# A change to a kernel

A Trainium2 kernel in Tile. Each change is traced through the code before it is run; then its result is given, and at the end why.

## The inputs

From the reference program:

~~~python
D_MODEL = 2048
BATCH = 1
SEQ = 256
DEPTH = 1
MIX_WIDTH = D_MODEL
POOL_WIDTH = MIX_WIDTH // 2
POOL_WINDOWS = (2, 4, 8, 16)
POOL_GROUP = POOL_WIDTH // len(POOL_WINDOWS)
ATTN_WIDTH = MIX_WIDTH - POOL_WIDTH
HEAD_DIM = 128
N_HEADS = ATTN_WIDTH // HEAD_DIM
DILATED_PATTERNS = ((128, 1), (512, 4), (2048, 16))
MAX_WINDOW = max(w for w, _ in DILATED_PATTERNS)
Q_BLOCK = 128
IN_WIDTH = POOL_WIDTH + 3 * ATTN_WIDTH
D_FF = 4 * D_MODEL
NORM_EPS = 1e-6
kernel_name = "hybrid_pool_dilated_attn_block"
_drawn_inputs = setup_inputs
def setup_inputs(seed: int = 0) -> dict:
    key = jax.random.key(seed)
    ks = jax.random.split(key, 12)
    f32 = jnp.float32
    x = jax.random.normal(ks[0], (BATCH, SEQ, D_MODEL), f32)
    norm_mix_g = 1.0 + 0.05 * jax.random.normal(ks[1], (DEPTH, D_MODEL), f32)
    w_in = jax.random.normal(ks[2], (DEPTH, D_MODEL, IN_WIDTH), f32) * D_MODEL ** -0.5
    pool_w = jax.random.normal(ks[3], (DEPTH, len(POOL_WINDOWS), POOL_GROUP, POOL_GROUP), f32) * POOL_GROUP ** -0.5
    pool_scale = 1.0 + 0.1 * jax.random.normal(ks[4], (DEPTH, POOL_WIDTH), f32)
    pool_out_norm_g = 1.0 + 0.05 * jax.random.normal(ks[5], (DEPTH, POOL_WIDTH), f32)
    attn_out_norm_g = 1.0 + 0.05 * jax.random.normal(ks[6], (DEPTH, ATTN_WIDTH), f32)
    w_out = jax.random.normal(ks[7], (DEPTH, MIX_WIDTH, D_MODEL), f32) * MIX_WIDTH ** -0.5
    norm_mlp_g = 1.0 + 0.05 * jax.random.normal(ks[8], (DEPTH, D_MODEL), f32)
    w_up = jax.random.normal(ks[9], (DEPTH, D_MODEL, D_FF), f32) * D_MODEL ** -0.5
    w_down = jax.random.normal(ks[10], (DEPTH, D_FF, D_MODEL), f32) * D_FF ** -0.5
    norm_final_g = 1.0 + 0.05 * jax.random.normal(ks[11], (D_MODEL,), f32)
    return {"x": x, "norm_mix_g": norm_mix_g, "w_in": w_in, "pool_w": pool_w,
            "pool_scale": pool_scale, "pool_out_norm_g": pool_out_norm_g,
            "attn_out_norm_g": attn_out_norm_g, "w_out": w_out, "norm_mlp_g": norm_mlp_g,
            "w_up": w_up, "w_down": w_down, "norm_final_g": norm_final_g}
def setup_inputs(seed=0):
    import zlib
    import numpy as np
    out = dict(_drawn_inputs(seed))
    spreads = {}
    factors = {}
    for name, (base, spread) in spreads.items():
        noise = np.random.default_rng([zlib.crc32(name.encode()), seed]).standard_normal(out[name].shape)
        drawn = base * np.exp(spread * noise) if base else spread * noise
        out[name] = __import__('jax').numpy.asarray(drawn.astype(out[name].dtype))
    for name, factor in factors.items():
        out[name] = (out[name] * factor).astype(out[name].dtype)
    return out
~~~

## The kernel

This version passes the check below.

~~~python
from contextlib import ExitStack
import concourse.bass as bass
import concourse.tile as tile
from concourse import mybir
from concourse._compat import with_exitstack
F32 = mybir.dt.float32
F32R = mybir.dt.float32r
AF = mybir.ActivationFunctionType
OP = mybir.AluOpType
AX = mybir.AxisListType
P = 128
S = 256
TT = S // P
D = 2048
KT = D // P
POOL = 1024
HD = 128
GROUPS = 4
GW = POOL // GROUPS
DFF = 8192
CA = 512
CB = 256
EPS = 1e-6
SCALE = HD ** -0.5
AHEAD = 4
RAW_AHEAD = 3
@with_exitstack
def hybrid_block(ctx: ExitStack, tc: tile.TileContext, xT, x, w_v, w_qkp, w_out, w_up, w_down,
                 pool_w, pool_scale, g_mix, g_cat, g_mlp, g_final, ident_in, negdist_in, lncount_in, out):
    nc = tc.nc
    ctx.enter_context(tc.manual_schedule())
    const = ctx.enter_context(tc.tile_pool(name="const", bufs=1))
    big = ctx.enter_context(tc.tile_pool(name="big", bufs=1))
    wraw = ctx.enter_context(tc.tile_pool(name="wraw", bufs=RAW_AHEAD + 1))
    wsplit = ctx.enter_context(tc.tile_pool(name="wsplit", bufs=AHEAD + 1))
    work = ctx.enter_context(tc.tile_pool(name="work", bufs=2))
    small = ctx.enter_context(tc.tile_pool(name="small", bufs=2))
    ps_acc = ctx.enter_context(tc.tile_pool(name="ps_acc", bufs=2, space=bass.MemoryType.PSUM))
    ps_tp = ctx.enter_context(tc.tile_pool(name="ps_tp", bufs=2, space=bass.MemoryType.PSUM))
    ps_at = ctx.enter_context(tc.tile_pool(name="ps_at", bufs=1, space=bass.MemoryType.PSUM))
    st = {}
    warm = const.tile([P, 1], F32, name="warm")
    nc.vector.memset(warm, 1.0)
    nc.scalar.activation(warm, warm, AF.Sqrt)
    gmix = const.tile([P, KT], F32, name="gmix")
    nc.scalar.dma_start(gmix, g_mix)
    h_op = big.tile([P, KT, 2, S], F32R, name="h_op", tag="setA")
    x_in = big.tile([P, 2, KT * S], F32, name="x_in", tag="setB")
    xt = x_in[:, 0].rearrange("p (k s) -> p k s", k=KT)
    xrows = x_in[:, 1].rearrange("p (t d) -> p t d", t=TT)
    def put(op, kt, src, gain):
        nc.scalar.activation(op[:, kt, 0], src, AF.Copy, scale=gain)
        nc.vector.scalar_tensor_tensor(op[:, kt, 1], src, gain, op[:, kt, 0].bitcast(F32),
                                       op0=OP.mult, op1=OP.subtract)
    def rsqrt_mean(ssq, n, name):
        m = small.tile([P, TT], F32, name=name + "_m", tag="rs_m")
        nc.vector.tensor_scalar(m, ssq, 1.0 / n, EPS, op0=OP.mult, op1=OP.add)
        s = small.tile([P, TT], F32, name=name + "_s", tag="rs_s")
        nc.scalar.activation(s, m, AF.Sqrt)
        r0 = small.tile([P, TT], F32, name=name + "_r0", tag="rs_r0")
        nc.vector.reciprocal(r0, s)
        t = small.tile([P, TT], F32, name=name + "_t", tag="rs_t")
        nc.vector.tensor_tensor(t, r0, r0, op=OP.mult)
        nc.vector.tensor_tensor(t, t, m, op=OP.mult)
        nc.vector.tensor_scalar(t, t, -0.5, 1.5, op0=OP.mult, op1=OP.add)
        r = const.tile([P, TT], F32, name=name)
        nc.vector.tensor_tensor(r, r0, t, op=OP.mult)
        return r
    order = []
    raws, splits, accs, tasks = {}, {}, {}, {}
    def load(t, pieces=1):
        if t >= len(order):
            return
        raws[t] = wraw.tile([P, 2048], F32, name="raw")
        n = 2048 // pieces
        for i in range(pieces):
            nc.sync.dma_start(raws[t][:, i * n:(i + 1) * n], order[t]["w"][:, i * n:(i + 1) * n])
    def split(s, pieces=1):
        t, half = divmod(s, 2)
        if t >= len(order):
            return
        src = raws[t][:, half * 1024:(half + 1) * 1024]
        hi = wsplit.tile([P, 1024], F32R, name="w_hi")
        lo = wsplit.tile([P, 1024], F32R, name="w_lo")
        splits[s] = (hi, lo)
        n = 1024 // pieces
        for i in range(pieces):
            c = slice(i * n, (i + 1) * n)
            nc.scalar.activation(hi[:, c], src[:, c], AF.Copy)
            nc.vector.tensor_tensor(lo[:, c], src[:, c], hi[:, c].bitcast(F32), op=OP.subtract)
    def products(s):
        t, half = divmod(s, 2)
        o = order[t]
        if half == 0 and o["first"]:
            accs[o["key"]] = ps_acc.tile([P, 2, 512], F32, name="acc")
        acc = accs[o["key"]]
        op = o["operand"]()
        hi, lo = splits.pop(s)
        kts = o["kts"]
        kts = kts[half * len(kts) // 2:(half + 1) * len(kts) // 2]
        for i, kt in enumerate(kts):
            first = o["first"] and half == 0 and i == 0
            last = o["last"] and half == 1 and i == len(kts) - 1
            if o["form"] == "A":
                c = slice(i * CA, (i + 1) * CA)
                for tt in range(TT):
                    q = slice(tt * P, (tt + 1) * P)
                    nc.tensor.matmul(acc[:, tt], op[:, kt, 0, q], hi[:, c], start=first, stop=False)
                    nc.tensor.matmul(acc[:, tt], op[:, kt, 0, q], lo[:, c], start=False, stop=False)
                    nc.tensor.matmul(acc[:, tt], op[:, kt, 1, q], hi[:, c], start=False, stop=last)
            else:
                for b in range(2):
                    c = slice(i * CB + b * P, i * CB + (b + 1) * P)
                    nc.tensor.matmul(acc[:, b], hi[:, c], op[:, kt].rearrange("p a s -> p (a s)"),
                                     start=first, stop=False)
                    nc.tensor.matmul(acc[:, b, S:], lo[:, c], op[:, kt, 0], start=False, stop=last)
    def add_a(w, key, kqs, operand, end):
        for n, kq in enumerate(kqs):
            order.append(dict(form="A", w=w(kq), kts=[kq * 4 + i for i in range(4)], key=key, first=n == 0,
                              last=n == len(kqs) - 1, operand=operand, end=end if n == len(kqs) - 1 else None))
    def add_b(w, key, operand, end):
        for n in range(2):
            order.append(dict(form="B", w=w(n), kts=[n * 8 + i for i in range(8)], key=key, first=n == 0,
                              last=n == 1, operand=operand, end=end if n == 1 else None))
    def at(step, f, *a):
        tasks.setdefault(step, []).append((f, a))
    def joined(key):
        acc = accs.pop(key)
        cross = work.tile([P, 2, S], F32, name="cross", tag="cross")
        nc.scalar.activation(cross, acc[:, :, S:], AF.Copy)
        z = work.tile([P, 2, S], F32, name="z", tag="z")
        nc.vector.tensor_tensor(z, acc[:, :, :S], cross, op=OP.add)
        return z
    def stat_x(tt):
        if tt == 0:
            st["ssx"] = const.tile([P, TT], F32, name="ssx")
        t = xrows[:, tt]
        nc.scalar.activation(t, t, AF.Square, accum_out=st["ssx"][:, tt:tt + 1])
    def norm_x():
        st["rx"] = rsqrt_mean(st["ssx"], D, "rx")
    def spread_rx():
        p = ps_tp.tile([P, S], F32, name="tp")
        for tt in range(TT):
            nc.tensor.transpose(p[:, tt * P:(tt + 1) * P], st["rx"][:, tt:tt + 1].to_broadcast([P, P]), ident)
        st["rrow"] = const.tile([P, S], F32, name="rrow")
        nc.vector.tensor_copy(st["rrow"], p)
    def scaled(key):
        z = joined(key)
        nc.vector.tensor_tensor(z, z, st["rrow"][:, None, :].to_broadcast([P, 2, S]), op=OP.mult)
        return z
    def evac_qk(step, key):
        z = scaled(key)
        t = work.tile([P, 2, 2, S], F32R, name=key[0] + "T", tag=key[0] + "T", bufs=2 if key[0] == "q" else 1)
        st[key] = t
        nc.scalar.activation(t[:, :, 0], z, AF.Copy)
        nc.vector.tensor_tensor(t[:, :, 1], z, t[:, :, 0].bitcast(F32), op=OP.subtract)
        if key[0] == "k":
            for i in range(2):
                h = key[1] * 2 + i
                b = step + 2 + 3 * i
                at(b, scores, h)
                at(b + 3, turn_p, h)
                at(b + 5, weigh, h)
            if key[1] == 3:
                at(step + 11, square_sums, "attn")
    def evac_v(step, key):
        acc = accs.pop(key)
        t = big.tile([P, TT, 2, CA], F32R, name="v_parts", tag="v%d" % key[1])
        st[key] = t
        for tt in range(TT):
            r = st["rx"][:, tt:tt + 1]
            nc.scalar.activation(t[:, tt, 0], acc[:, tt], AF.Copy, scale=r)
            nc.vector.scalar_tensor_tensor(t[:, tt, 1], acc[:, tt], r, t[:, tt, 0].bitcast(F32),
                                           op0=OP.mult, op1=OP.subtract)
    def scores(h):
        q, k = st["q", h // 2][:, h % 2], st["k", h // 2][:, h % 2]
        bias = work.tile([P, 384], F32, name="bias", tag="bias", bufs=1)
        nc.vector.scalar_tensor_tensor(bias, negdist, 2.0 ** -(h + 1), lncount, op0=OP.mult, op1=OP.add)
        p = ps_at.tile([P, 384], F32, name="sc", tag="sc")
        for qs, n, c in ((slice(P, 2 * P), S, slice(0, S)), (slice(0, P), P, slice(S, S + P))):
            nc.tensor.matmul(p[:, c], q[:, 0, qs], k[:, 0, :n], start=True, stop=False)
            nc.tensor.matmul(p[:, c], q[:, 0, qs], k[:, 1, :n], start=False, stop=False)
            nc.tensor.matmul(p[:, c], q[:, 1, qs], k[:, 0, :n], start=False, stop=True)
        s = work.tile([P, 384], F32, name="s", tag="s", bufs=1)
        nc.vector.scalar_tensor_tensor(s, p, SCALE, bias, op0=OP.mult, op1=OP.add)
        m = small.tile([P, TT], F32, name="m", tag="m")
        nc.vector.tensor_reduce(m[:, 1:2], s[:, :S], axis=AX.X, op=OP.max, negate=True)
        nc.vector.tensor_reduce(m[:, 0:1], s[:, S:], axis=AX.X, op=OP.max, negate=True)
        den = small.tile([P, TT], F32, name="den", tag="den")
        e = work.tile([P, 384], F32, name="e", tag="e")
        nc.scalar.activation(e[:, :S], s[:, :S], AF.Exp, bias=m[:, 1:2], accum_out=den[:, 1:2])
        nc.scalar.activation(e[:, S:], s[:, S:], AF.Exp, bias=m[:, 0:1], accum_out=den[:, 0:1])
        rden = small.tile([P, TT], F32, name="rden", tag="rden")
        nc.vector.reciprocal(rden, den)
        nc.vector.tensor_scalar(e[:, :S], e[:, :S], rden[:, 1:2], None, op0=OP.mult)
        nc.vector.tensor_scalar(e[:, S:], e[:, S:], rden[:, 0:1], None, op0=OP.mult)
        st["e", h] = e
    def turn_p(h):
        e = st.pop(("e", h))
        p = ps_tp.tile([P, 384], F32, name="tp")
        for to, of in ((0, 2), (1, 0), (2, 1)):
            nc.tensor.transpose(p[:, to * P:(to + 1) * P], e[:, of * P:(of + 1) * P], ident)
        eT = work.tile([P, 2, 384], F32R, name="eT", tag="eT", bufs=1)
        nc.scalar.activation(eT[:, 0], p, AF.Copy)
        nc.vector.tensor_tensor(eT[:, 1], p, eT[:, 0].bitcast(F32), op=OP.subtract)
        st["eT", h] = eT
    def weigh(h):
        eT = st.pop(("eT", h))
        v = st["v", h // 4]
        c = slice(h % 4 * HD, (h % 4 + 1) * HD)
        p = ps_at.tile([P, S], F32, name="pv", tag="pv")
        for kt, o, e in ((0, slice(0, S), slice(0, S)), (1, slice(P, S), slice(S, S + P))):
            nc.tensor.matmul(p[:, o], v[:, kt, 0, c], eT[:, 0, e], start=kt == 0, stop=False)
            nc.tensor.matmul(p[:, o], v[:, kt, 0, c], eT[:, 1, e], start=False, stop=False)
            nc.tensor.matmul(p[:, o], v[:, kt, 1, c], eT[:, 0, e], start=False, stop=kt == 1)
        put(y_op(), 8 + h, p, gcat[:, 8 + h:9 + h])
        squares("attn", p, 1.0, h == 0)
    def y_op():
        if "y" not in st:
            st["y"] = big.tile([P, KT, 2, S], F32R, name="y_op", tag="setB")
        return st["y"]
    def squares(name, src, scale, first):
        if first:
            st["sq", name] = const.tile([P, S], F32, name="sq_" + name)
            nc.scalar.activation(st["sq", name], src, AF.Square, scale=scale)
        else:
            t = work.tile([P, S], F32, name="sqt", tag="sqt", bufs=1)
            nc.scalar.activation(t, src, AF.Square, scale=scale)
            nc.gpsimd.tensor_tensor(st["sq", name], st["sq", name], t, op=OP.add)
    def square_sums(name):
        p = ps_tp.tile([P, TT], F32, name="tp")
        for tt in range(TT):
            nc.tensor.matmul(p[:, tt:tt + 1], st["sq", name][:, tt * P:(tt + 1) * P], ones, start=True, stop=True)
        st["r", name] = rsqrt_mean(p, POOL, "r_" + name)
    def evac_pool(step, key):
        g = key[1]
        a = u = scaled(key)
        w = 1
        for n in range(g + 1):
            b = work.tile([P, 2, S], F32, name="win", tag="cross")
            nc.vector.tensor_tensor(b[:, :, w:], a[:, :, w:], a[:, :, :S - w], op=OP.add)
            nc.vector.tensor_copy(b[:, :, :w], a[:, :, :w])
            a, w = b, 2 * w
        nc.vector.tensor_tensor(a[:, :, :w], a[:, :, :w], rpos[:, None, :w].to_broadcast([P, 2, w]), op=OP.mult)
        nc.vector.tensor_scalar(a[:, :, w:], a[:, :, w:], 1.0 / w, None, op0=OP.mult)
        nc.vector.tensor_tensor(a, a, u, op=OP.subtract)
        d = work.tile([P, 2, 2, S], F32R, name="d", tag="qT")
        nc.scalar.activation(d[:, :, 0], a, AF.Copy)
        nc.vector.tensor_tensor(d[:, :, 1], a, d[:, :, 0].bitcast(F32), op=OP.subtract)
        def mix():
            p = ps_at.tile([P, 2, S], F32, name="sc", tag="sc")
            for b in range(2):
                for k in range(2):
                    c = slice((g * 2 + k) * GW + b * P, (g * 2 + k) * GW + (b + 1) * P)
                    w_hi, w_lo = (part[:, c] for part in st["pw"])
                    nc.tensor.matmul(p[:, b], w_hi, d[:, k, 0], start=k == 0, stop=False)
                    nc.tensor.matmul(p[:, b], w_hi, d[:, k, 1], start=False, stop=False)
                    nc.tensor.matmul(p[:, b], w_lo, d[:, k, 0], start=False, stop=k == 1)
            for b in range(2):
                n = g * 2 + b
                put(y_op(), n, p[:, b], gpool[:, n:n + 1])
                squares("pool", p[:, b], psc[:, n:n + 1], n == 0)
        at(step + 4, mix)
        if g == GROUPS - 1:
            at(step + 7, square_sums, "pool")
    def h_operand():
        return h_op
    def pair(kind, n, base, f):
        add_b(lambda i: w_qkp[base + n, i], (kind, n), h_operand, f)
    for half in range(2):
        add_a(lambda kq, half=half: w_v[half, kq], ("v", half), range(4), h_operand, evac_v)
        for n in (2 * half, 2 * half + 1):
            pair("q", n, 4, evac_qk)
            pair("k", n, 8, evac_qk)
    for n in range(GROUPS):
        pair("p", n, 0, evac_pool)
    def load_rows():
        st["xr"] = [big.tile([P, D], F32, name="xr", tag="v%d" % tt) for tt in range(TT)]
        for tt in range(TT):
            nc.sync.dma_start(st["xr"][tt], x[tt * P:(tt + 1) * P, :])
    def evac_out(step, key):
        name, c = key
        acc = accs.pop(key)
        xr = st["xr"]
        cols = slice(c * CA, (c + 1) * CA)
        for tt in range(TT):
            nc.vector.scalar_tensor_tensor(xr[tt][:, cols], acc[:, tt], st["r", name][:, tt:tt + 1], xr[tt][:, cols],
                                           op0=OP.mult, op1=OP.add)
        if name == "attn":
            return
        if c == 0:
            st["x1"] = big.tile([P, KT, 2, S], F32R, name="x1_op", tag="setA")
        x1 = st["x1"]
        def turn(i):
            p = ps_tp.tile([P, 2, S], F32, name="tp")
            for b in range(2):
                k = c * 4 + 2 * i + b
                for tt in range(TT):
                    nc.tensor.transpose(p[:, b, tt * P:(tt + 1) * P], xr[tt][:, k * P:(k + 1) * P], ident)
            for b in range(2):
                k = c * 4 + 2 * i + b
                put(x1, k, p[:, b], gmlp[:, k:k + 1])
        at(step + 1, turn, 0)
        at(step + 1, turn, 1)
        at(step + 2, row_squares, "ss1", c)
        if c == 3:
            at(step + 6, norm_x1)
    def row_squares(name, c):
        if name not in st:
            st[name] = const.tile([P, TT, 4], F32, name=name)
        for tt in range(TT):
            junk = work.tile([P, CA], F32, name="junk", tag="cross")
            nc.scalar.activation(junk, st["xr"][tt][:, c * CA:(c + 1) * CA], AF.Square,
                                 accum_out=st[name][:, tt, c:c + 1])
    def row_norm(name):
        ss = small.tile([P, TT], F32, name=name + "_t", tag="ssf")
        nc.vector.tensor_reduce(ss, st[name], axis=AX.X, op=OP.add)
        return rsqrt_mean(ss, D, name + "_r")
    def norm_x1():
        r = row_norm("ss1")
        st["r1sq"] = const.tile([P, TT], F32, name="r1sq")
        nc.vector.tensor_tensor(st["r1sq"], r, r, op=OP.mult)
    n_in = 2 * len(order)
    for name, kqs in (("attn", (2, 3)), ("pool", (0, 1))):
        for c in range(4):
            add_a(lambda kq, c=c: w_out[c, kq], (name, c), kqs, y_op, evac_out)
    def evac_up(step, key):
        b, c = key[1:]
        if c == 0:
            st["act", b] = big.tile([P, KT, 2, S], F32R, name="act", tag="setB")
        act = st["act", b]
        z = joined(key)
        nc.vector.scalar_tensor_tensor(z, z, 0.0, z, op0=OP.max, op1=OP.mult)
        k = slice(2 * c, 2 * c + 2)
        nc.scalar.activation(act[:, k, 0], z, AF.Copy)
        nc.vector.tensor_tensor(act[:, k, 1], z, act[:, k, 0].bitcast(F32), op=OP.subtract)
    def evac_down(step, key):
        b, c = key[1:]
        acc = accs.pop(key)
        xr = st["xr"]
        cols = slice(c * CA, (c + 1) * CA)
        for tt in range(TT):
            nc.vector.scalar_tensor_tensor(xr[tt][:, cols], acc[:, tt], st["r1sq"][:, tt:tt + 1], xr[tt][:, cols],
                                           op0=OP.mult, op1=OP.add)
        if b == 3:
            row_squares("ss2", c)
            for tt in range(TT):
                nc.vector.tensor_tensor(xr[tt][:, cols], xr[tt][:, cols], st["gfin"][:, cols], op=OP.mult)
    for b in range(4):
        for c in range(8):
            add_b(lambda i, b=b, c=c: w_up[b * 8 + c, i], ("u", b, c), lambda: st["x1"], evac_up)
        for c in range(4):
            add_a(lambda kq, b=b, c=c: w_down[b, c, kq], ("d", b, c), range(4), lambda b=b: st["act", b], evac_down)
    def load_xT(k0, n):
        nc.sync.dma_start(xt[:, k0:k0 + n], xT[:, k0:k0 + n, :])
    def load_x(tt):
        nc.sync.dma_start(xrows[:, tt], x[tt * P:(tt + 1) * P, :])
    def put_xT(k0, n):
        for k in range(k0, k0 + n):
            put(h_op, k, xt[:, k], gmix[:, k:k + 1])
    load_xT(0, 2)
    load(0, pieces=4)
    load_xT(2, 2)
    load_xT(4, 4)
    load(1, pieces=2)
    load_xT(8, 4)
    load(2)
    load_xT(12, 4)
    load(3)
    load_x(0)
    put_xT(0, 1)
    split(0, pieces=2)
    put_xT(1, 3)
    split(1, pieces=2)
    put_xT(4, 4)
    split(2)
    split(3)
    put_xT(8, 4)
    at(0, put_xT, 12, 4)
    at(0, load_x, 1)
    at(3, stat_x, 0)
    at(5, stat_x, 1)
    at(5, norm_x)
    at(10, spread_rx)
    ident = const.tile([P, P], F32, name="ident")
    nc.gpsimd.dma_start(ident, ident_in)
    gcat = const.tile([P, KT], F32, name="gcat")
    nc.gpsimd.dma_start(gcat, g_cat)
    gmlp = const.tile([P, KT], F32, name="gmlp")
    nc.gpsimd.dma_start(gmlp, g_mlp)
    psc = const.tile([P, 8], F32, name="psc")
    nc.gpsimd.dma_start(psc, pool_scale)
    negdist = const.tile([P, 384], F32, name="negdist")
    nc.gpsimd.dma_start(negdist, negdist_in)
    lncount = const.tile([P, 384], F32, name="lncount")
    nc.gpsimd.dma_start(lncount, lncount_in)
    ones = const.tile([P, 1], F32, name="ones")
    nc.gpsimd.memset(ones, 1.0)
    rpos = const.tile([P, 16], F32, name="rpos")
    for n in range(16):
        nc.gpsimd.memset(rpos[:, n:n + 1], 1.0 / (n + 1))
    gpool = const.tile([P, 8], F32, name="gpool")
    nc.gpsimd.tensor_tensor(gpool, gcat[:, :8], psc, op=OP.mult)
    def load_pool_w():
        st["pw_raw"] = wraw.tile([P, 2048], F32, name="raw")
        nc.sync.dma_start(st["pw_raw"], pool_w)
    def split_pool_w():
        hi = big.tile([P, 2048], F32R, name="pw_hi", tag="late0")
        lo = big.tile([P, 2048], F32R, name="pw_lo", tag="late1")
        st["pw"] = hi, lo
        raw = st["pw_raw"]
        nc.scalar.activation(hi, raw, AF.Copy)
        nc.vector.tensor_tensor(lo, raw, hi.bitcast(F32), op=OP.subtract)
    def load_final():
        st["gfin"] = big.tile([P, D], F32, name="gfin", tag="late0")
        nc.gpsimd.dma_start(st["gfin"], g_final.to_broadcast([P, D]))
    at(30, load_pool_w)
    at(36, split_pool_w)
    at(n_in - 2, load_rows)
    at(n_in + 60, load_final)
    n_steps = 2 * len(order)
    for s in range(n_steps):
        split(s + AHEAD)
        if s % 2 == 0:
            load(s // 2 + RAW_AHEAD + 1)
        products(s)
        t, half = divmod(s, 2)
        if half == 1 and order[t]["end"]:
            order[t]["end"](s, order[t]["key"])
        for f, a in tasks.pop(s, ()):
            f(*a)
    for s in sorted(tasks):
        for f, a in tasks[s]:
            f(*a)
    xr = st["xr"]
    rf = row_norm("ss2")
    o = big.tile([P, D], F32, name="o", tag="late1")
    for tt in range(TT):
        for i in range(2):
            cols = slice(i * (D // 2), (i + 1) * (D // 2))
            dst = o[:, cols] if tt == 0 else xr[tt][:, cols]
            if i:
                nc.scalar.activation(dst, xr[tt][:, cols], AF.Copy, scale=rf[:, tt:tt + 1])
            else:
                nc.vector.tensor_scalar(dst, xr[tt][:, cols], rf[:, tt:tt + 1], None, op0=OP.mult)
            nc.sync.dma_start(out[tt * P:(tt + 1) * P, cols], dst)
def kernel(x, norm_mix_g, w_in, pool_w, pool_scale, pool_out_norm_g, attn_out_norm_g, w_out, norm_mlp_g,
           w_up, w_down, norm_final_g):
    import numpy as np
    import concourse.bacc as bacc
    from concourse.bass_utils import run_bass_kernel_spmd
    def tiles(w, k, c):
        rows, cols = w.shape
        return np.ascontiguousarray(
            w.reshape(rows // D, KT // k, k, P, cols // c, c).transpose(0, 4, 1, 3, 2, 5)
        ).reshape(rows // D, cols // c, KT // k, P, k * c)
    def columns(g):
        return np.ascontiguousarray(g.reshape(-1, P).T)
    i = np.arange(P)[:, None]
    dist = np.concatenate([P + i - np.arange(S)[None], i - np.arange(P)[None]], axis=1)
    count = (dist <= 128) * 1 + (dist % 4 == 0) + (dist % 16 == 0)
    count = np.where(dist >= 0, count, 0)
    lncount = np.where(count > 0, np.log(np.maximum(count, 1)), -1e30).astype(np.float32)
    x2 = np.asarray(x).reshape(S, D)
    w_in2 = np.asarray(w_in)[0]
    arrays = {
        "xT": np.ascontiguousarray(x2.T.reshape(KT, P, S).transpose(1, 0, 2)),
        "x": np.ascontiguousarray(x2),
        "w_v": tiles(w_in2[:, 3072:], 4, CA)[0],
        "w_qkp": tiles(w_in2[:, :3072], 8, CB)[0],
        "w_out": tiles(np.asarray(w_out)[0], 4, CA)[0],
        "w_up": tiles(np.asarray(w_up)[0], 8, CB)[0],
        "w_down": tiles(np.asarray(w_down)[0], 4, CA),
        "pool_w": np.ascontiguousarray(
            np.asarray(pool_w)[0].reshape(GROUPS, 2, P, GW).transpose(2, 0, 1, 3)).reshape(P, GROUPS * 2 * GW),
        "pool_scale": columns(np.asarray(pool_scale)[0]),
        "g_mix": columns(np.asarray(norm_mix_g)[0]),
        "g_cat": columns(np.concatenate([np.asarray(pool_out_norm_g)[0], np.asarray(attn_out_norm_g)[0]])),
        "g_mlp": columns(np.asarray(norm_mlp_g)[0]),
        "g_final": np.ascontiguousarray(np.asarray(norm_final_g).reshape(1, D)),
        "ident_in": np.eye(P, dtype=np.float32),
        "negdist_in": (-dist).astype(np.float32),
        "lncount_in": lncount,
    }
    nc = bacc.Bacc("TRN2", target_bir_lowering=False, num_devices=1)
    args = {n: nc.dram_tensor(n + "_dram", a.shape, mybir.dt.from_np(a.dtype), kind="ExternalInput").ap()
            for n, a in arrays.items()}
    out = nc.dram_tensor("out_dram", (S, D), F32, kind="ExternalOutput").ap()
    with tile.TileContext(nc) as tc:
        hybrid_block(tc, out=out, **args)
    r = run_bass_kernel_spmd(nc, [{n + "_dram": a for n, a in arrays.items()}], core_ids=[0])
    return r.results[0]["out_dram"].reshape(1, S, D)
~~~

## The check

Each version is built for the chip and then run in the instruction-level simulator with its race detector on. The run must end, and the outputs must be finite and agree with the reference within bounds. A version can fail by a data race, a semaphore race, a deadlock, NaN or inf, wrong values, a read of memory that it has not written, or a refusal by the build. The simulator fills memory that was never written with NaN and refuses most reads of bytes that still belong to an earlier tile. Tile gives a tile its slot at its first write; tiles of one tag take their slots in the order in which the code first writes them, while other ready work may be reordered; a deadlock over slots is found when the kernel is built.

## Change 1, to the kernel above

~~~diff
--- before.py
+++ after.py
@@ -138,6 +138,8 @@
         nc.scalar.activation(t, t, AF.Square, accum_out=st["ssx"][:, tt:tt + 1])
     def norm_x():
         st["rx"] = rsqrt_mean(st["ssx"], D, "rx")
+        st["rq"] = const.tile([P, TT], F32, name="rq")
+        nc.vector.tensor_scalar(st["rq"], st["rx"], SCALE, None, op0=OP.mult)
     def spread_rx():
         p = ps_tp.tile([P, S], F32, name="tp")
         for tt in range(TT):
@@ -149,7 +151,7 @@
         nc.vector.tensor_tensor(z, z, st["rrow"][:, None, :].to_broadcast([P, 2, S]), op=OP.mult)
         return z
     def evac_qk(step, key):
-        z = scaled(key)
+        z = scaled(key) if key[0] == "k" else joined(key)
         t = work.tile([P, 2, 2, S], F32R, name=key[0] + "T", tag=key[0] + "T", bufs=2 if key[0] == "q" else 1)
         st[key] = t
         nc.scalar.activation(t[:, :, 0], z, AF.Copy)
@@ -182,7 +184,9 @@
             nc.tensor.matmul(p[:, c], q[:, 0, qs], k[:, 1, :n], start=False, stop=False)
             nc.tensor.matmul(p[:, c], q[:, 1, qs], k[:, 0, :n], start=False, stop=True)
         s = work.tile([P, 384], F32, name="s", tag="s", bufs=1)
-        nc.vector.scalar_tensor_tensor(s, p, SCALE, bias, op0=OP.mult, op1=OP.add)
+        for tt, c in ((1, slice(0, S)), (0, slice(S, S + P))):
+            nc.vector.scalar_tensor_tensor(s[:, c], p[:, c], st["rq"][:, tt:tt + 1], bias[:, c],
+                                           op0=OP.mult, op1=OP.add)
         m = small.tile([P, TT], F32, name="m", tag="m")
         nc.vector.tensor_reduce(m[:, 1:2], s[:, :S], axis=AX.X, op=OP.max, negate=True)
         nc.vector.tensor_reduce(m[:, 0:1], s[:, S:], axis=AX.X, op=OP.max, negate=True)
@@ -265,17 +269,15 @@
             at(step + 7, square_sums, "pool")
     def h_operand():
         return h_op
-    def pair(kind, n, base, f):
-        add_b(lambda i: w_qkp[base + n, i], (kind, n), h_operand, f)
-    for half in range(2):
-        add_a(lambda kq, half=half: w_v[half, kq], ("v", half), range(4), h_operand, evac_v)
-        for n in (2 * half, 2 * half + 1):
-            pair("q", n, 4, evac_qk)
-            pair("k", n, 8, evac_qk)
-    for n in range(GROUPS):
-        pair("p", n, 0, evac_pool)
+    for kind, n in (("v", 0), ("q", 0), ("k", 0), ("p", 0), ("q", 1), ("k", 1), ("p", 1), ("v", 1),
+                    ("p", 2), ("q", 2), ("k", 2), ("p", 3), ("q", 3), ("k", 3)):
+        if kind == "v":
+            add_a(lambda kq, n=n: w_v[n, kq], ("v", n), range(4), h_operand, evac_v)
+        else:
+            base, f = {"p": (0, evac_pool), "q": (4, evac_qk), "k": (8, evac_qk)}[kind]
+            add_b(lambda i, n=base + n: w_qkp[n, i], (kind, n), h_operand, f)
     def load_rows():
-        st["xr"] = [big.tile([P, D], F32, name="xr", tag="v%d" % tt) for tt in range(TT)]
+        st["xr"] = [big.tile([P, D], F32, name="xr", tag="late%d" % tt) for tt in range(TT)]
         for tt in range(TT):
             nc.sync.dma_start(st["xr"][tt], x[tt * P:(tt + 1) * P, :])
     def evac_out(step, key):
@@ -286,7 +288,7 @@
         for tt in range(TT):
             nc.vector.scalar_tensor_tensor(xr[tt][:, cols], acc[:, tt], st["r", name][:, tt:tt + 1], xr[tt][:, cols],
                                            op0=OP.mult, op1=OP.add)
-        if name == "attn":
+        if name == "pool":
             return
         if c == 0:
             st["x1"] = big.tile([P, KT, 2, S], F32R, name="x1_op", tag="setA")
@@ -321,7 +323,7 @@
         st["r1sq"] = const.tile([P, TT], F32, name="r1sq")
         nc.vector.tensor_tensor(st["r1sq"], r, r, op=OP.mult)
     n_in = 2 * len(order)
-    for name, kqs in (("attn", (2, 3)), ("pool", (0, 1))):
+    for name, kqs in (("pool", (0, 1)), ("attn", (2, 3))):
         for c in range(4):
             add_a(lambda kq, c=c: w_out[c, kq], (name, c), kqs, y_op, evac_out)
     def evac_up(step, key):
@@ -404,18 +406,20 @@
     def load_pool_w():
         st["pw_raw"] = wraw.tile([P, 2048], F32, name="raw")
         nc.sync.dma_start(st["pw_raw"], pool_w)
-    def split_pool_w():
-        hi = big.tile([P, 2048], F32R, name="pw_hi", tag="late0")
-        lo = big.tile([P, 2048], F32R, name="pw_lo", tag="late1")
-        st["pw"] = hi, lo
-        raw = st["pw_raw"]
-        nc.scalar.activation(hi, raw, AF.Copy)
-        nc.vector.tensor_tensor(lo, raw, hi.bitcast(F32), op=OP.subtract)
+    def split_pool_w(half):
+        if half == 0:
+            st["pw"] = (big.tile([P, 2048], F32R, name="pw_hi", tag="late0"),
+                        big.tile([P, 2048], F32R, name="pw_lo", tag="late1"))
+        c = slice(half * 1024, (half + 1) * 1024)
+        hi, lo = (part[:, c] for part in st["pw"])
+        nc.scalar.activation(hi, st["pw_raw"][:, c], AF.Copy)
+        nc.vector.tensor_tensor(lo, st["pw_raw"][:, c], hi.bitcast(F32), op=OP.subtract)
     def load_final():
-        st["gfin"] = big.tile([P, D], F32, name="gfin", tag="late0")
+        st["gfin"] = big.tile([P, D], F32, name="gfin", tag="v0")
         nc.gpsimd.dma_start(st["gfin"], g_final.to_broadcast([P, D]))
-    at(30, load_pool_w)
-    at(36, split_pool_w)
+    at(11, load_pool_w)
+    at(14, split_pool_w, 0)
+    at(16, split_pool_w, 1)
     at(n_in - 2, load_rows)
     at(n_in + 60, load_final)
     n_steps = 2 * len(order)
@@ -434,7 +438,7 @@
             f(*a)
     xr = st["xr"]
     rf = row_norm("ss2")
-    o = big.tile([P, D], F32, name="o", tag="late1")
+    o = big.tile([P, D], F32, name="o", tag="v1")
     for tt in range(TT):
         for i in range(2):
             cols = slice(i * (D // 2), (i + 1) * (D // 2))
~~~

### Trace

1. The diff in order.
 - `norm_x`: adds const tile `rq` [128, 2] F32 and a VectorE `tensor_scalar`.
 - `evac_qk`: q takes `joined` instead of `scaled`.
 - `scores`: one VectorE op on PSUM tag `sc` becomes two, with `st["rq"][:, tt:tt + 1]` as scalar.
 - The projection order interleaves v, q, k and p.
 - `xr` moves from tags v0/v1 to late0/late1.
 - `evac_out` and its order: pool first, then attn.
 - `split_pool_w` is halved; its load and splits move to steps 11, 14 and 16.
 - `gfin` moves to tag v0, `o` to tag v1.

2. Steps of the new order (A takes 8 steps, B takes 4), by the step that evacuates: v0 7, q0 11, k0 15, p0 19, q1 23, k1 27, p1 31, v1 39, p2 43, q2 47, k2 51, p3 55, q3 59, k3 63. There are 32 tiles, so `n_in` = 64 as before. Inside a step the order is split, load, products, evacuation, tasks. The lambdas bind `n=n` or `n=base + n`, and `add_a`/`add_b` call them at once; indices p 0-3, q 4-7, k 8-11 match the old bases.

3. `rq`: is it written before it is read? `norm_x` runs at 5, and the first `scores` at 15+2 = 17. Operands are SBUF F32 with one immediate. `rrow` is written at 10; its first reader is now k0 at 15. `evac_v` reads `rx` at 7. Every reader follows its writer.

4. Is the scaling still right? Previously both q and k were scaled by the row factor and the product by SCALE. Now k keeps its factor and q's moves to the score row. In `scores` the partition is the query: columns 0:256 come from `slice(P, 2 * P)`, token tile 1, scaled by `rq[:, 1]`; columns 256:384 from tile 0, scaled by `rq[:, 0]`. `rx[p, tt]` belongs to token tt*128+p, as `xrows` is laid out. The pairs `(1, slice(0, S)), (0, slice(S, S + P))` match. Each op has one PSUM tensor (`p`), an SBUF tensor and a [128,1] scalar; the Trainium skill allows a VectorE instruction one PSUM tensor input, and a pointer scalar does not count. The two ops together write all 384 columns of `s` before the reductions read it.

5. Head tasks. k0 at 15: h0 scores 17, turn 20, weigh 22; h1 20, 23, 25. k1 at 27: h2 29, 32, 34; h3 32, 35, 37. k2 at 51: h4 53, 56, 58; h5 56, 59, 61. k3 at 63: h6 65, 68, 70; h7 68, 71, 73; attn sums at 74. Heads 0-3 read v0 (7), heads 4-7 read v1 (39). The mixes run at 23, 35, 47 and 59; pool sums at 62, where `squares` has accumulated groups 0..3 in order, n == 0 first.

6. Tag `qT` has two slots and now takes q and d interleaved. First writes: q0 11, d0 19, q1 23, d1 31, d2 43, q2 47, d3 55, q3 59. Could a writer wait for a reader issued later?
 - q1 replaces q0, whose last reader is scores h1 at 20.
 - d1 replaces d0, read by the mix at 23.
 - d2 replaces q1, read until 32.
 - q2 replaces d1, read at 35; d2's mix at 47 comes after q2's evacuation, but d2 is in the other slot.
 - d3 replaces d2, read at 47.
 - q3 replaces q2, read until 56; again d3's mix at 59 comes later, in the other slot.

 No writer needs a later instruction. Tag `kT`, one slot: k1 27 after 20, k2 51 after 32, k3 63 after 56. Also clear.

7. Tag `raw`, four slots, with `pw_raw` inserted at 11. Sequence: raw8 (issued at 8), raw9 (10), pw (11), raw10 (12), raw11 (14), raw12 (16), raw13 (18). pw takes the slot of raw6, split at 8 and 9. raw11 needs raw8, whose second half is `split(17)` at 13. raw12 needs raw9, `split(19)` at 15. raw13 at 18 needs pw, last read by `split_pool_w(1)` at 16. Every release precedes its claimant in program order, so the sync queue cannot block the loads behind it.

8. Pool weights: the two halves write columns 0:1024 and 1024:2048 of both parts at 14 and 16; the first mix, at 23, reads columns 0:512. The last, at 59, reads up to 2047. Nothing unwritten is read.

9. Tags late0/late1: `xr` is first written at 62, by DMAs that must wait for the mix at 59; that mix depends only on earlier loads. First reader is pool c=0 at 67. Does another tile want late0 or late1 afterwards? `gfin` and `o` moved away, so `xr` lives to the end. Tag v0: last reader weigh h3 at 37, `gfin` at 124. Tag v1: last reader weigh h7 at 73, `o` at the end. All these tiles are 8192 bytes, so the slots do not grow.

10. Output projection: pool steps 64-79, attn 80-95. Pool products read y tiles 0-7, put by 59; attn products at 80 read tiles 8-15, the last put at 73. Row factors: pool 62 before 67, attn 74 before 83. `if name == "pool": return` leaves the turning to the attn pass, when both parts are in `xr`. `turn` for c=3 runs at 96, while `products(96)` reads x1 k 0-3; k 12-15 are read at 99. y is created at weigh h0 (22), after `x_in`'s last reader (5); x1 takes setA after h_op's last product at 63.

11. PSUM: `sc` users run at 17, 20, 23, 29, 32, 35, 47, 53, 56, 59, 65, 68, each evacuating inside its own function, in one bank. Groups in a bank run one after another, so a later `start` does not disturb an open one. Pool counts are unchanged: 4 + 2 + 2 banks.

12. Space, in bytes per partition: big 98304, raw 32768, splits 40960, work 30720, small 512 and const about 7328 with 32-byte padding make 210592. `rq` adds 32, giving 210624 against about 208 KiB. It fits, with about 2.2 KiB left.

13. Weighing: no fault was met. The riskiest new access is the `xr` DMA into late0/late1 at 62; the p3 mix at `step + 4` = 59 is issued before it and closes it. The next riskiest is the `qT` interleaving, closed by the order in step 6. The forecast is a pass.

Verdict before the run: it passes the check (chance of passing: 93 in 100).

### Result

The version passed the check.

## Why change 1 passed

A near version deadlocked:

~~~text
DeadlockException: Deadlock detected!
Tile xr_1979 (needed by I-1981, InstDMACopy from kernel.py::282) is waiting for a slot of tag 'v1' of pool 'big' (bufs=1); all of that tag's slots are held by v_parts_1288.
If the tiles on a line above must be live at the same time, raise bufs= for their tag or give some of them another tag.
  line 493, in kernel: with tile.TileContext(nc) as tc:
~~~

From that version to this one:

~~~diff
--- before.py
+++ after.py
@@ -278,5 +278,5 @@
             add_b(lambda i, n=base + n: w_qkp[n, i], (kind, n), h_operand, f)
     def load_rows():
-        st["xr"] = [big.tile([P, D], F32, name="xr", tag="v%d" % tt) for tt in range(TT)]
+        st["xr"] = [big.tile([P, D], F32, name="xr", tag="late%d" % tt) for tt in range(TT)]
         for tt in range(TT):
             nc.sync.dma_start(st["xr"][tt], x[tt * P:(tt + 1) * P, :])
@@ -416,5 +416,5 @@
         nc.vector.tensor_tensor(lo, st["pw_raw"][:, c], hi.bitcast(F32), op=OP.subtract)
     def load_final():
-        st["gfin"] = big.tile([P, D], F32, name="gfin", tag="late0")
+        st["gfin"] = big.tile([P, D], F32, name="gfin", tag="v0")
         nc.gpsimd.dma_start(st["gfin"], g_final.to_broadcast([P, D]))
     at(11, load_pool_w)
@@ -439,5 +439,5 @@
     xr = st["xr"]
     rf = row_norm("ss2")
-    o = big.tile([P, D], F32, name="o", tag="late1")
+    o = big.tile([P, D], F32, name="o", tag="v1")
     for tt in range(TT):
         for i in range(2):
~~~

The easiest place to break is the slot that `load_rows` takes at step 62 (`n_in - 2`). Change 1 puts k3 last, so its evacuation is at 63 and heads 6 and 7 run `weigh` at 70 and 73, reading `v_parts` in tag v1.

The near version still has `tag="v%d" % tt`. Its message names exactly that: `xr` wants v1, held by `v_parts_1288`. The rest of the cycle is likely, since the message does not print it. The second `xr` row must be loaded before `evac_out` of ("pool", 0) at 67 reads it. The VectorE work of `scores` for head 7 at 68 is written after that, under `manual_schedule()`, and `weigh` at 73 needs its result. Weight loads from step 64 on also stand behind the blocked DMA on `nc.sync`.

Here `tag="late%d" % tt` gives `xr` the slots of `pw_hi` and `pw_lo`, last read by the p3 mix at 59, before 62. `gfin` in v0 (124, last reader 37) and `o` in v1 (at the end) come after the readers.

The kernel before the change also put `xr` in v0/v1 at 62, but there k3 ended at 47 and head 7's `weigh` ran at 57.

The rule, from the message and the task's slot rule: a one-slot tag's next tile needs every reader of the last one to be able to finish first.

On a chip. No chip run of this version is shown, and a pass in the simulator leaves that open.

The trace in hindsight. The forecast was right. Step 9 decided it, with the head times of step 5: late0/late1 are free after the mix at 59, while v1 is read until 73. The recount agrees: 64 projection steps, sums at 62 and 74, the `qT` and `raw` orders, 8 PSUM banks, 210624 bytes of about 208 KiB. The run settles the `qT` interleaving, the `raw` slot for `pw_raw` and the space total for the build and simulator. No step rested on left-out lines. Step 9 did not say that the old tag v1 would have blocked; the near run shows it.

To carry over. When a reordering moves the last readers of a one-slot tile later, recompute their steps and compare them with the step that first writes the next tile of that tag, and with what must wait behind that write.
